# A change to a kernel

A Trainium2 kernel in Tile for eight cores. Each change is traced through the code before it is run; then its result is given, and at the end why.

## The inputs

From the reference program:

~~~python
D_MODEL = 1024
BATCH = 1
SEQ = 512
DEPTH = 1
D_PLE = 256
N_ATTN_HEADS = 8
HEAD_DIM = 64
D_ATTN = N_ATTN_HEADS * HEAD_DIM
N_GMLP_GROUPS = 8
GMLP_GROUP_DIM = 64
D_GMLP = N_GMLP_GROUPS * GMLP_GROUP_DIM
D_MIX = D_ATTN + D_GMLP
D_IN_PROJ = 3 * D_ATTN + 2 * D_GMLP
D_FF = 4 * D_MODEL
MOBA_BLOCK = 256
MOBA_TOPK = 3
Q_CHUNK = 128
GMLP_CHUNK = 128
ROPE_THETA = 500000.0
ROPE_DIM = HEAD_DIM // 4
NORM_EPS = 1e-6
NEG_INF = -1e30
kernel_name = "hymba_moba_gmlp_hybrid_layer"
_drawn_inputs = setup_float32
def setup_float32(seed: int = 0) -> dict:
    key = jax.random.key(0)
    ks = jax.random.split(key, 20)
    f32 = jnp.float32
    def nrm(k, shape, scale):
        return jax.random.normal(k, shape, f32) * scale
    def gain(k, shape):
        return 1.0 + 0.05 * jax.random.normal(k, shape, f32)
    return {
        "x": jax.random.normal(ks[0], (BATCH, SEQ, D_MODEL), f32),
        "p": jax.random.normal(ks[1], (DEPTH, BATCH, SEQ, D_PLE), f32),
        "mix_pre_g": gain(ks[2], (DEPTH, D_MODEL)),
        "w_in": nrm(ks[3], (DEPTH, D_MODEL, D_IN_PROJ), D_MODEL ** -0.5),
        "gmlp_ln_g": gain(ks[4], (DEPTH, D_GMLP)),
        "gmlp_ln_b": nrm(ks[5], (DEPTH, D_GMLP), 0.02),
        "w_s": nrm(ks[6], (DEPTH, N_GMLP_GROUPS, GMLP_CHUNK, GMLP_CHUNK), GMLP_CHUNK ** -0.5),
        "b_s": 1.0 + 0.1 * jax.random.normal(ks[7], (DEPTH, N_GMLP_GROUPS, GMLP_CHUNK), f32),
        "attn_out_g": gain(ks[8], (DEPTH, D_ATTN)),
        "gmlp_out_g": gain(ks[9], (DEPTH, D_GMLP)),
        "w_o": nrm(ks[10], (DEPTH, D_MIX, D_MODEL), D_MIX ** -0.5),
        "mix_post_g": gain(ks[11], (DEPTH, D_MODEL)),
        "mlp_pre_g": gain(ks[12], (DEPTH, D_MODEL)),
        "w_up": nrm(ks[13], (DEPTH, D_MODEL, D_FF), D_MODEL ** -0.5),
        "w_down": nrm(ks[14], (DEPTH, D_FF, D_MODEL), D_FF ** -0.5),
        "mlp_post_g": gain(ks[15], (DEPTH, D_MODEL)),
        "w_ple": nrm(ks[16], (DEPTH, D_PLE, D_MODEL), D_PLE ** -0.5),
        "w_ple_gate": nrm(ks[17], (DEPTH, D_MODEL, D_MODEL), D_MODEL ** -0.5),
        "b_ple_gate": nrm(ks[18], (DEPTH, D_MODEL), 0.02),
        "ple_post_g": gain(ks[19], (DEPTH, D_MODEL)),
    }
def setup_float32(seed=0):
    import zlib
    import numpy as np
    out = dict(_drawn_inputs(seed))
    spreads = {}
    factors = {}
    for name, (base, spread) in spreads.items():
        noise = np.random.default_rng([zlib.crc32(name.encode()), seed]).standard_normal(out[name].shape)
        drawn = base * np.exp(spread * noise) if base else spread * noise
        out[name] = __import__('jax').numpy.asarray(drawn.astype(out[name].dtype))
    for name, factor in factors.items():
        out[name] = (out[name] * factor).astype(out[name].dtype)
    return out
def setup_inputs():
    return {k: jnp.asarray(v).astype(jnp.bfloat16) for k, v in setup_float32(0).items()}
~~~

## The kernel

This version passes the check below.

~~~python
from contextlib import ExitStack
import numpy as np
import ml_dtypes
from concourse import mybir
import concourse.bass as bass
from concourse.masks import make_identity
F32 = mybir.dt.float32
BF = mybir.dt.bfloat16
AF = mybir.ActivationFunctionType
ALU = mybir.AluOpType
AX = mybir.AxisListType
W8 = ("core_a", "core_b", "hbm")
G8 = [list(range(8))]
EPS = 1e-6
NEG = -1e30
def input_shard_spec():
    return {
        "gmlp_ln_g": (None, W8),
        "gmlp_ln_b": (None, W8),
        "w_s": (None, W8, None, None),
        "b_s": (None, W8, None),
        "w_up": (None, None, W8),
        "w_down": (None, W8, None),
    }
def _tables():
    pos = np.arange(512, dtype=np.float32)
    half = 8
    inv = np.float32(500000.0) ** (-np.arange(half, dtype=np.float32) / np.float32(half))
    ang = pos[:, None] * inv[None, :].astype(np.float32)
    cos, sin = np.cos(ang), np.sin(ang)
    c16 = np.concatenate([cos, cos], 1).reshape(4, 128, 16).transpose(1, 0, 2)
    s16 = np.concatenate([-sin, sin], 1).reshape(4, 128, 16).transpose(1, 0, 2)
    i = np.arange(128)
    quad = (i[:, None] % 32 == i[None, :] % 32).astype(np.float32)
    f32 = np.concatenate([c16.reshape(128, 64), s16.reshape(128, 64)], 1).astype(np.float32)
    cmask = np.where(i[None, :] <= i[:, None], 0.0, NEG).astype(np.float32)
    tril_t = (i[:, None] <= i[None, :]).astype(np.float32)
    sel = np.zeros((128, 2, 32), np.float32)
    for r in range(8):
        for k in range(16):
            for m in range(2):
                sel[r * 16 + k, m, m * 16 + k] = 1
    ind = np.zeros((128, 2), np.float32)
    ind[:64, 0] = 1
    ind[64:, 1] = 1
    ones = np.zeros((128, 64), np.float32)
    ones[0] = 1
    qind = np.zeros((128, 128), np.float32)
    for q in range(4):
        qind[q, q * 32:(q + 1) * 32] = 1
    b16 = np.concatenate([cmask, tril_t, sel.reshape(128, 64), ones, ind, qind, quad], 1).astype(ml_dtypes.bfloat16)
    return f32, b16
def kernel(tc, ins, outs):
    nc = tc.nc
    out = outs[0]
    V, S, P, T, SP = nc.vector, nc.scalar, nc.gpsimd, nc.tensor, nc.sync
    f32np, b16np = _tables()
    f32d = nc.inline_tensor(f32np, name="tab_f32")
    b16d = nc.inline_tensor(b16np, name="tab_b16")
    E = mybir.EngineType
    with tc.sbuf_pool(name="sb", bufs=1) as sb, tc.psum_pool(name="ps", bufs=1) as psp:
        def st(shape, dt, name, bufs=1):
            return sb.tile(shape, dt, name=name, bufs=bufs)
        def pa(shape=(128, 512), dt=F32):
            return psp.tile(list(shape), dt, name="pa", tag="pa", bufs=4)
        def pt(shape, dt=BF):
            return psp.tile(list(shape), dt, name="pt", tag="pt", bufs=2)
        def pm(shape, dt=F32):
            return psp.tile(list(shape), dt, name="pm", tag="pm", bufs=1)
        def po(shape, dt=F32):
            return psp.tile(list(shape), dt, name="po", tag="po", bufs=1)
        xs = [st([128, 1024], BF, f"x{c}") for c in range(4)]
        win = st([128, 8, 5, 64], BF, "win")
        ident_t = st([128, 128], BF, "ident")
        cb = st([128, 514], BF, "cb")
        cf = st([128, 128], F32, "cf")
        quad_t = st([128, 128], BF, "quad")
        gx = st([128, 8], BF, "gx")
        gst = st([24, 128], BF, "gst")
        ws = st([128, 128], BF, "ws")
        lng = st([128, 64], BF, "lng")
        lnb = st([128, 64], BF, "lnb")
        bsr = st([1, 128], BF, "bsr")
        G4 = st([4, 2, 256], BF, "G4")
        grow = [st([128, 256], F32 if j == 0 else BF, f"grow{j}") for j in range(4)]
        xmy = [st([128, 256], BF, f"xmy{i}") for i in range(2)]
        psb = st([64, 256], BF, "psb")
        wo = st([128, 8, 1024], BF, "wo")
        wup = st([128, 8, 512], BF, "wup")
        wdn = st([128, 4, 1024], BF, "wdn")
        wple = st([128, 2, 1024], BF, "wple")
        wgt = st([128, 8, 1024], BF, "wgt")
        def load_x(eng, c):
            eng.dma_start(out=xs[c][:], in_=ins["x"][0, c * 128:(c + 1) * 128, :])
        make_identity(nc, ident_t[:])
        load_x(SP, 0)
        load_x(S, 1)
        S.dma_start(out=gx[:], in_=ins["mix_pre_g"][0].rearrange("(p k) -> p k", k=8))
        S.preload_act_table(AF.Gelu)
        pid_s = SP.partition_id()
        w5 = ins["w_in"][0].rearrange("(p kt) (b h d) -> p (kt b) h d", p=128, b=5, h=8)
        for a, b in ((0, 3), (3, 5), (5, 7), (7, 8)):
            SP.dma_start(out=win[:, a:b].rearrange("p k b d -> p (k b) d"),
                         in_=w5[:, a * 5:b * 5, bass.ds(pid_s, 1), :].rearrange("p b o d -> p b (o d)"))
        SP.dma_start(out=cf[:], in_=f32d[:])
        load_x(SP, 2)
        SP.dma_start(out=cb[:], in_=b16d[:, 0:514])
        SP.dma_start(out=ws[:], in_=ins["w_s"][0, 0])
        load_x(SP, 3)
        SP.dma_start(out=lnb[:], in_=ins["gmlp_ln_b"][0:1, :].broadcast_to([128, 64]))
        SP.dma_start(out=bsr[:], in_=ins["b_s"][0, 0:1, :])
        SP.dma_start(out=lng[:], in_=ins["gmlp_ln_g"][0:1, :].broadcast_to([128, 64]))
        def load_misc():
            P.dma_start(out=gst[8:16, 0:64], in_=ins["attn_out_g"][0].rearrange("(k p) -> k p", p=64))
            P.dma_start(out=gst[8:16, 64:128], in_=ins["gmlp_out_g"][0].rearrange("(k p) -> k p", p=64))
            P.dma_start(out=gst[16:24, :], in_=ins["mlp_post_g"][0].rearrange("(k p) -> k p", p=128))
            P.dma_start(out=gst[0:8, :], in_=ins["mlp_pre_g"][0].rearrange("(k p) -> k p", p=128))
            P.dma_start(out=G4[:, 0, :], in_=ins["mix_post_g"][0].rearrange("(q f) -> q f", q=4))
        def load_g4():
            SP.dma_start(out=G4[:, 1, :], in_=ins["b_ple_gate"][0].rearrange("(q f) -> q f", q=4))
        def load_row(j):
            nm_ = ("mix_post_g", "mlp_post_g", "ple_post_g", "b_ple_gate")[j]
            SP.dma_start(out=grow[j][:], in_=ins[nm_][0:1].rearrange("o (q f) -> q o f", q=4).broadcast_to([4, 32, 256]))
        wov = ins["w_o"][0].rearrange("(b r d) n -> b d r n", b=2, d=64)
        def load_wo(b, r):
            SP.dma_start(out=wo[b * 64:(b + 1) * 64, r:r + 2, :], in_=wov[b, :, r:r + 2, :])
        def load_wo1(b, r):
            V.memset(wo[b * 64:(b + 1) * 64, r:r + 2, 0:1], 0.0)
            load_wo(b, r)
        def load_xr(i):
            SP.dma_start(out=xmy[i][:], in_=ins["x"][0, bass.ds(pid_s * 32 + i * 256, 32), :].rearrange("r (q f) -> q r f", q=4))
        wupv = ins["w_up"][0].rearrange("(k p) n -> p k n", p=128)
        wdnv = ins["w_down"][0].rearrange("(k p) n -> p k n", p=128)
        wgtv = ins["w_ple_gate"][0].rearrange("(k p) n -> p k n", p=128)
        def load_wup(k):
            if k < 2:
                V.memset(wup[:, k:k + 2, 0:1], 0.0)
            SP.dma_start(out=wup[:, k:k + 2, :], in_=wupv[:, k:k + 2, :])
        def load_wdn(f):
            V.memset(wdn[:, f, 0:1], 0.0)
            SP.dma_start(out=wdn[:, f, :], in_=wdnv[:, f, :])
        def load_quad():
            SP.dma_start(out=quad_t[:], in_=b16d[:, 514:642])
        def load_psb():
            SP.dma_start(out=psb[:], in_=ins["p"][0, 0].rearrange("(i r) f -> i r f", i=2)[:, bass.ds(pid_s * 32, 32), :])
        def load_ple():
            SP.dma_start(out=wple[:], in_=ins["w_ple"][0].rearrange("(k p) n -> p k n", p=128))
        def load_wgt(k):
            if k not in (2, 5):
                V.memset(wgt[:, k, 0:1], 0.0)
            SP.dma_start(out=wgt[:, k, :], in_=wgtv[:, k, :])
        wz = st([128, 512], BF, "wz")
        V.memset(wz[:], 0.5)
        ident = ident_t[:]
        cmask = cb[:, 0:128]
        trilt = cb[:, 128:256]
        sel = cb[:, 256:320].rearrange("p (m c) -> p m c", m=2)
        ones1 = cb[0:1, 320:384]
        ind = cb[:, 384:386]
        qind = cb[0:4, 386:514]
        C16 = cf[:, 0:64].rearrange("p (c o d) -> p c o d", c=4, o=1)
        S16 = cf[:, 64:128].rearrange("p (c o d) -> p c o d", c=4, o=1)
        quad = quad_t[:]
        nhalf = st([128, 4], F32, "nhalf")
        V.memset(nhalf[:], -0.5)
        epst = st([128, 1], F32, "epst")
        P.memset(epst[:], EPS)
        H = range(2)
        st_src = [st([128, 2, 6], F32, f"st_src{i}") for i in H]
        st_all = [st([128, 8, 2, 6], F32, f"st_all{i}") for i in H]
        mixT = [st([128, 256], BF, f"mixT{i}") for i in H]
        mixA = [st([128, 8, 32], BF, f"mixA{i}") for i in H]
        hTm = {(i, g): st([128, 4, 32], BF, f"hTm{i}{g}") for i in H for g in (0, 1)}
        hTk = {(i, g): ((0, 2), (2, 4)) if g == 0 else ((0, 4),) for i in H for g in (0, 1)}
        hTa = {(i, g, a): st([128, 8, b - a, 32], BF, f"hTa{i}{g}{a}") for (i, g), ks in hTk.items() for a, b in ks}
        part = [st([128, 1024], BF, f"part{m}") for m in range(4)]
        pall = [st([128, 1024], BF, f"pall{m}") for m in range(4)]
        ob = [st([128, 256], BF, f"ob{i}") for i in H]
        oall = [st([128, 8, 256], BF, f"oall{i}") for i in H]
        opieces = {i: tuple((q * 32, q * 32 + 32) for q in range(4)) for i in H}
        xbufs = [[t[:] for t in st_all + mixA + [t for (i, g, a), t in hTa.items() if i == 0]],
              [t[:] for (i, g, a), t in hTa.items() if i == 1] + [t[:] for t in pall[0:3]] + [pall[3][:, 0:512], pall[3][:, 512:1024]],
              [oall[i][a:b] for i in H for a, b in opieces[i]]]
        with tc.manual_schedule(engines={E.PE, E.DVE, E.Activation, E.SP, E.Pool}), ExitStack() as stack, nc.allow_low_precision(reason="the quarter sums feed a bf16 matmul; each is summed in float32 and rounded once"):
            coll = {}
            def exchange(bufs):
                stack.close()
                coll["cc"] = stack.enter_context(tc.collective(replica_groups=G8, shared_outs=bufs, sems=len(bufs)))
                coll["sems"] = iter(coll["cc"].sems)
            class cc:
                @staticmethod
                def wait_inc(*a, **k):
                    return coll["cc"].wait_inc(*a, **k)
            exchange(xbufs[0])
            def bcast(dst, src, **kw):
                sm = next(coll["sems"])
                inc = coll["cc"].remote_dma_broadcast_einops(dst, src, remote_sem=sm, **kw)
                return sm, inc
            def warm(n, wp=None):
                if wp is None:
                    wp = pa()[:]
                for _ in range(n):
                    T.matmul(wp, lhsT=wz[:, 0:wp.shape[0]], rhs=wz[:, 0:wp.shape[1]], start=True, stop=True)
            def v2(name, w=1, dt=F32):
                return [st([128, w], dt, f"{name}{i}") for i in H]
            ssx = v2("ssx", 2)
            ms = v2("ms", 2)
            rx = v2("rx", 2)
            A = [st([128, 2, 320], BF, f"A{i}") for i in H]
            qkT = [st([64, 2, 256], BF, f"qkT{i}") for i in H]
            uT = [st([128, 256], BF, f"uT{i}") for i in H]
            xT = [st([128, 8, 128], BF, f"xT{c}") for c in range(4)]
            gT = st([128, 24], F32, "gT")
            gTb = st([128, 8, 32], BF, "gTb")
            pj = {}
            tpx = {}
            def x_sq(c, eng):
                jk = st([128, 1024], BF, "jk", bufs=2)
                acc = ssx[c // 2][:, c % 2:c % 2 + 1]
                if eng is S:
                    S.activation(jk[:], xs[c][:], AF.Square, accum_out=acc)
                else:
                    eng.scalar_tensor_tensor(jk[:], xs[c][:], 1.0, xs[c][:], ALU.mult, ALU.mult, accum_out=acc)
            def x_tr(c):
                if c >= 2:
                    t = pa([128, 8, 128], BF)
                    tpx[c] = [t[:, 0:4], t[:, 4:8]]
                else:
                    tpx[c] = [f([128, 4, 128], BF)[:] for f in ((pt, pt), (pa, po))[c]]
                for k in range(8):
                    T.transpose(tpx[c][k // 4][:, k % 4, :], xs[c][:].rearrange("s (p k) -> s k p", k=8)[:, k, :], ident)
            def x_cp(c, a, b):
                if c >= 2:
                    V.tensor_copy(xT[c][:, a:b, :], tpx[c][a // 4])
                    return
                V.tensor_tensor(xT[c][:, a:b, :], tpx[c][a // 4],
                                gx[:, a:b].rearrange("p (k o) -> p k o", o=1).broadcast_to([128, b - a, 128]), ALU.mult)
            gxf = st([128, 8], F32, "gxf")
            win2 = st([128, 8, 320], BF, "win2")
            def fold(k):
                (V if k < 6 else P).tensor_scalar(win2[:, k, :], win[:, k].rearrange("p b d -> p (b d)"), gxf[:, k:k + 1], None, ALU.mult)
            def x_r(i):
                V.tensor_scalar(ms[i][:], ssx[i][:], 1.0 / 1024, EPS, ALU.mult, ALU.add)
                P.tensor_tensor(rx[i][:], ms[i][:], nhalf[:, 0:2], ALU.pow)
            def x_r1(c):
                i, j = c // 2, slice(c % 2, c % 2 + 1)
                V.tensor_scalar(ms[i][:, j], ssx[i][:, j], 1.0 / 1024, EPS, ALU.mult, ALU.add)
                P.tensor_tensor(rx[i][:, j], ms[i][:, j], nhalf[:, 0:1], ALU.pow)
            def proj(ks, cs):
                for k in ks:
                    for c in cs:
                        T.matmul(pj[c][:], lhsT=xT[c][:, k, :], rhs=win[:, k].rearrange("p b d -> p (b d)") if c < 2 else win2[:, k, :],
                                 start=(k == 0), stop=(k == 7))
            def evac(c):
                i, j = c // 2, slice(c % 2, c % 2 + 1)
                if i == 1:
                    S.activation(A[i][:, c % 2, 0:192], pj[c][:, 0:192], AF.Copy, scale=rx[i][:, j])
                    return
                V.tensor_scalar(A[i][:, c % 2, 0:128], pj[c][:, 0:128], rx[i][:, j], None, ALU.mult)
            def evac_v(c):
                S.activation(A[c // 2][:, c % 2, 128:192], pj[c][:, 128:192], AF.Copy, scale=rx[c // 2][:, c % 2:c % 2 + 1])
            def gelu(c):
                S.activation(A[c // 2][:, c % 2, 192:320], pj[c][:, 192:320], AF.Gelu, scale=rx[c // 2][:, c % 2:c % 2 + 1])
            rp = {}
            def rope(i):
                qk = A[i][:, :, 0:128].rearrange("p c (b d) -> p c b d", b=2)
                t1 = st([128, 2, 2, 16], F32, "t1", bufs=2)
                t2 = st([128, 2, 2, 16], F32, "t2", bufs=2)
                cs = slice(2 * i, 2 * i + 2)
                V.tensor_tensor(t1[:], qk[:, :, :, 0:16], C16[:, cs].broadcast_to([128, 2, 2, 16]), ALU.mult)
                V.tensor_tensor(t2[:, :, :, 0:8], qk[:, :, :, 8:16], S16[:, cs, :, 0:8].broadcast_to([128, 2, 2, 8]), ALU.mult)
                V.tensor_tensor(t2[:, :, :, 8:16], qk[:, :, :, 0:8], S16[:, cs, :, 8:16].broadcast_to([128, 2, 2, 8]), ALU.mult)
                rp[i] = (qk, t1, t2)
            def rope_b(i):
                qk, t1, t2 = rp[i]
                V.tensor_tensor(qk[:, :, :, 0:16], t1[:], t2[:], ALU.add)
            def stats(i):
                for j in H:
                    V.bn_stats(st_src[i][:, j, :], A[i][:, j, 256:320])
                sm, inc = bcast(st_all[i][:].rearrange("p r c s -> p r (c s)"), st_src[i][:].rearrange("p c s -> p (c s)"),
                                repeat="R p f -> S p R f")
                cc.wait_inc(sm, inc, acquire=[st_all[i][:]])
            qkp = {}
            def qk_tr(i):
                qps = pt([64, 2, 2, 128])
                for j in H:
                    for b in H:
                        T.transpose(qps[:, b, j, :], A[i][:, j, b * 64:(b + 1) * 64], ident)
                qkp[i] = qps
            def qk_cp(i):
                qps = qkp[i]
                if i == 1:
                    S.activation(qkT[i][:, 0, :], qps[:, 0].rearrange("p j d -> p (j d)"), AF.Copy, scale=0.125)
                    S.copy(qkT[i][:, 1, :], qps[:, 1].rearrange("p j d -> p (j d)"))
                    return
                V.tensor_scalar(qkT[i][:, 0, :], qps[:, 0].rearrange("p j d -> p (j d)"), 0.125, None, ALU.mult)
                V.tensor_copy(qkT[i][:, 1, :], qps[:, 1].rearrange("p j d -> p (j d)"))
            for i in H:
                P.memset(uT[i][0:64, :], 1.0)
            utp = {}
            def u_tr(i):
                ups = pt([128, 2, 128])
                for j in H:
                    T.transpose(ups[64:128, j, :], A[i][:, j, 192:256], ident)
                utp[i] = ups
            def u_cp(i):
                S.copy(uT[i][64:128, :], utp[i][64:128].rearrange("p j d -> p (j d)"))
            sps = {}
            def scores(c):
                sp = sps[c] = pa()
                qT = qkT[c // 2][:, 0, (c % 2) * 128:(c % 2 + 1) * 128]
                lo = 0
                if c >= 2:
                    T.matmul(sp[:, 0:256], lhsT=qT, rhs=qkT[0][:, 1, :], start=True, stop=False)
                    lo = 256
                n = (c + 1) * 128
                T.matmul(sp[:, lo:n], lhsT=qT, rhs=qkT[c // 2][:, 1, 0:n - lo], start=(c < 2), stop=False)
                T.matmul(sp[:, c * 128:n], lhsT=ident, rhs=cmask, start=False, stop=True)
            prs = [st([128, 512], BF, f"pr{c}") for c in range(4)]
            pTs = [st([128, 4, 128], BF, f"pT{c}") for c in range(4)]
            nms = [st([128, 1], F32, f"nms{c}") for c in range(4)]
            rss = [st([128, 1], F32, f"rss{c}") for c in range(4)]
            ris = [st([128, 1], F32, f"ris{c}") for c in range(4)]
            def mx(c):
                V.tensor_reduce(nms[c][:], sps[c][:, 0:(c + 1) * 128], AX.X, ALU.max, negate=True)
            def ex(c):
                n = (c + 1) * 128
                S.activation(prs[c][:, 0:n], sps[c][:, 0:n], AF.Exp, bias=nms[c][:, 0:1], accum_out=rss[c][:])
            def psr(c):
                V.reciprocal(ris[c][:], rss[c][:])
            def psc(c):
                n = (c + 1) * 128
                V.tensor_scalar(prs[c][:, 0:n], prs[c][:, 0:n], ris[c][:, 0:1], None, ALU.mult)
            ppp = {}
            def ptr(c):
                pps = pt([128, 4, 128])
                for k in range(c + 1):
                    T.transpose(pps[:, k, :], prs[c][:, k * 128:(k + 1) * 128], ident)
                ppp[c] = pps
            def pcp(c, cp):
                cp(pTs[c][:, 0:c + 1, :], ppp[c][:, 0:c + 1, :])
            psM = {}
            wsT = st([128, 128], BF, "wsT")
            def ws_prep():
                wsT_ps = pt([128, 128])
                T.transpose(wsT_ps[:], ws[:], ident)
                V.tensor_tensor(wsT[:], wsT_ps[:], trilt, ALU.mult)
            def g_bias(i):
                psM[i] = po([128, 256])
                w2 = wsT[:].rearrange("p (o t) -> p o t", o=1).broadcast_to([128, 2, 128])
                b2 = bsr[:].rearrange("p (o t) -> p o t", o=1).broadcast_to([1, 2, 128])
                if i == 0:
                    T.matmul(psM[i][64:128, :], lhsT=lnb[:], rhs=w2, start=True, stop=False)
                T.matmul(psM[i][64:128, :], lhsT=ones1, rhs=b2, start=(i == 1), stop=False)
            def pv(c):
                j = c % 2
                for k in range(c + 1):
                    T.matmul(psM[c // 2][0:64, j * 128:(j + 1) * 128], lhsT=A[k // 2][:, k % 2, 128:192], rhs=pTs[c][:, k, :], start=(k == 0), stop=(k == c))
            mv = [st([128, 2, 2], F32, f"mv{i}") for i in H]
            lv, rl = v2("lv", 2), v2("rl", 2)
            vn = [st([128, 2, 64], BF, f"vn{i}") for i in H]
            vg = [st([128, 2, 64], BF, f"vg{i}") for i in H]
            def aggr(i):
                for j in H:
                    V.bn_aggr(mv[i][:, j, :], st_all[i][:, :, j, :])
            def aggr2(i):
                V.tensor_scalar(lv[i][:], mv[i][:, :, 1], EPS, None, ALU.add)
                P.tensor_tensor(rl[i][:], lv[i][:], nhalf[:, 0:2], ALU.pow)
            def ln_apply(i, js=H):
                for j in js:
                    V.tensor_scalar(vn[i][:, j, :], A[i][:, j, 256:320], mv[i][:, j, 0:1], rl[i][:, j:j + 1], ALU.subtract, ALU.mult)
            def ln_gain(i):
                V.tensor_tensor(vg[i][:], vn[i][:], lng[:].rearrange("p (o d) -> p o d", o=1).broadcast_to([128, 2, 64]), ALU.mult)
                if i == 1:
                    V.tensor_tensor(vg[i][:], vg[i][:], lnb[:].rearrange("p (o d) -> p o d", o=1).broadcast_to([128, 2, 64]), ALU.add)
            def g_mm(i):
                for j in H:
                    T.matmul(psM[i][64:128, j * 128:(j + 1) * 128], lhsT=vg[i][:, j, :], rhs=wsT[:], start=False, stop=(j == 1))
            def mix_out(i):
                V.tensor_tensor(mixT[i][:], psM[i][:], uT[i][:], ALU.mult)
                sm, inc = bcast(mixA[i][:], mixT[i][:].rearrange("p (s f) -> p s f", s=8), rearrange="R p S f -> S p R f")
                cc.wait_inc(sm, inc, acquire=[mixA[i][:]])
            def gains():
                gT_ps2 = pt([128, 24])
                T.transpose(gT_ps2[:], gst[:], ident[0:24, 0:24])
                S.copy(gT[:], gT_ps2[:])
                P.tensor_copy(gTb[:], gT[:, 8:16].rearrange("p (r o) -> p r o", o=1).broadcast_to([128, 8, 32]))
            def rows0():
                gp = pt([128, 256], F32)
                T.matmul(gp[:], lhsT=qind, rhs=G4[:, 0, :], start=True, stop=True)
                S.copy(grow[0][:], gp[:])
            mixG = [st([128, 8, 32], BF, f"mixG{i}") for i in H]
            sq = [st([128, 8, 32], BF, f"sq{i}") for i in H]
            mrag, rag = v2("mrag", 2), v2("rag", 2)
            ragc = st([128, 1], F32, "ragc")
            psA, psB = {}, {}
            o1, o, og, h1 = v2("o1_", 256), v2("o_", 256), v2("og_", 256), v2("h1_", 256)
            ogb = [st([128, 256], BF, "ogb")]
            rd = st([128, 128], BF, "rd")
            h1b = st([128, 256], BF, "h1b")
            h1T = [st([128, 4, 32], BF, f"h1T{j}") for j in H]
            ss1, m1, r1 = v2("ss1_", 1, BF), v2("m1_"), v2("r1_")
            ss2 = st([128, 2], BF, "ss2")
            t2_, e2 = [st([128, 2], F32, n) for n in ("tt2", "e2")]
            jq = st([128, 256], BF, "jq")
            jv = st([128, 256], BF, "jv")
            def quad_sum(ss, n=1, alloc=pm):
                pp = alloc([128, n], F32)
                T.matmul(pp[:], lhsT=quad, rhs=ss, start=True, stop=True)
                return pp
            htp = {}
            def wo_a(i):
                if i == 0:
                    V.tensor_tensor(sq[i][:], mixA[i][:], mixA[i][:], ALU.mult)
                else:
                    S.activation(sq[i][:], mixA[i][:], AF.Square)
                V.tensor_tensor(mixG[i][:], mixA[i][:], gTb[:], ALU.mult)
            rpp = {}
            def wo_stat(i):
                rps = rpp[i] = pm([128, 2])
                for r in range(8):
                    for q in range(4):
                        T.matmul(rps[q * 32:(q + 1) * 32, :], lhsT=sq[i][:, r, :], rhs=ind, start=(r == 0), stop=(r == 7))
            def wo_rag(i):
                V.tensor_scalar(mrag[i][:], rpp[i][:], 1.0 / 512, EPS, ALU.mult, ALU.add)
                P.tensor_tensor(rag[i][:], mrag[i][:], nhalf[:, 0:2], ALU.pow)
            def wo_mm(i, rs=range(8)):
                if 0 in rs:
                    psA[i], psB[i] = pa([128, 256]), pa([128, 256])
                for r in rs:
                    for q in range(4):
                        for b, ps in ((0, psA[i]), (1, psB[i])):
                            T.matmul(ps[q * 32:(q + 1) * 32, :], lhsT=mixG[i][b * 64:(b + 1) * 64, r, :],
                                     rhs=wo[b * 64:(b + 1) * 64, r, q * 256:(q + 1) * 256], start=(r == 0), stop=(r == 7))
            def wo_b(i):
                if i == 0:
                    S.copy(ragc[:], rag[i][:, 0:1])
                S.activation(o1[i][:], psA[i][:], AF.Copy, scale=rag[i][:, 0:1])
                V.scalar_tensor_tensor(o[i][:], psB[i][:], rag[i][:, 1:2], o1[i][:], ALU.mult, ALU.add)
                if i == 0:
                    ple_tr()
                    ple_cp()
                V.scalar_tensor_tensor(jv[:], o[i][:], 1.0, o[i][:], ALU.mult, ALU.mult, accum_out=ss1[i][:])
                P.tensor_tensor((ogb if i == 0 else og)[i][:], o[i][:], grow[0][:], ALU.mult)
            def wo_c(i):
                pp = quad_sum(ss1[i][:])
                if i == 1:
                    S.activation(m1[i][:], pp[:], AF.Ln, scale=1.0 / 1024, bias=epst[:, 0:1])
                    S.activation(r1[i][:], m1[i][:], AF.Exp, scale=-0.5)
                    return
                V.tensor_scalar(m1[i][:], pp[:], 1.0 / 1024, EPS, ALU.mult, ALU.add)
                P.tensor_tensor(r1[i][:], m1[i][:], nhalf[:, 0:1], ALU.pow)
            def wo_x():
                hp = pa([128, 2, 4, 32])
                htp[0] = [hp[:, j] for j in H]
            def wo_d1(i):
                if i == 1:
                    V.scalar_tensor_tensor(h1b[:], og[i][:], r1[i][:, 0:1], xmy[i][:], ALU.mult, ALU.add)
                    htp[i] = [pt([128, 4, 32])[:] for j in H]
                    for j in H:
                        T.transpose(htp[i][j].rearrange("p q i -> p (q i)"), h1b[:, j * 128:(j + 1) * 128], ident)
                    return
                V.tensor_scalar(rd[:], ident, r1[i][:, 0:1], None, ALU.mult)
                P.tensor_tensor(og[i][:], o[i][:], grow[0][:], ALU.mult)
                for j in H:
                    hp = htp[i][j].rearrange("p q i -> p (q i)")
                    c = slice(j * 128, (j + 1) * 128)
                    T.matmul(hp, lhsT=xmy[i][:, c], rhs=ident, start=True, stop=False)
                    T.matmul(hp, lhsT=ogb[i][:, c], rhs=rd[:], start=False, stop=True)
            def wo_d2(i):
                hps = htp[i]
                if i == 1:
                    S.copy(h1T[1][:], hps[1])
                for g in H:
                    sent = []
                    for a, b in hTk[i, g]:
                        V.tensor_tensor(hTm[i, g][:, a:b], hps[g][:, a:b],
                                        gT[:, 0:8].rearrange("p (q j o) -> p j q o", j=2, o=1)[:, g, a:b].broadcast_to([128, b - a, 32]), ALU.mult)
                        sent.append(bcast(hTa[i, g, a][:].rearrange("p r k i -> p r (k i)"), hTm[i, g][:, a:b].rearrange("p k i -> p (k i)"), repeat="R p f -> S p R f"))
                    for (a, b), (sm, inc) in zip(hTk[i, g], sent):
                        cc.wait_inc(sm, inc, acquire=[hTa[i, g, a][:]])
                if i == 1:
                    S.copy(h1T[0][:], hps[0])
            def h1_a(i):
                V.scalar_tensor_tensor(h1[i][:], og[i][:], r1[i][:, 0:1], xmy[i][:], ALU.mult, ALU.add)
                V.scalar_tensor_tensor(jv[:], h1[i][:], 1.0, h1[i][:], ALU.mult, ALU.mult, accum_out=ss2[:, i:i + 1])
            def h1_b():
                pp = quad_sum(ss2[:], 2)
                V.tensor_scalar(t2_[:], pp[:], 1.0 / 1024, EPS, ALU.mult, ALU.add)
                V.scalar_tensor_tensor(e2[:], t2_[:], EPS, t2_[:], ALU.mult, ALU.mult)
            ple = v2("ple_", 256)
            pTt = st([128, 2, 64], BF, "pTt")
            ffT = st([128, 4, 4, 8, 16], BF, "ffT")
            plt = {}
            def ple_tr():
                ppt = pt([128, 2, 64])
                for k in range(2):
                    T.transpose(ppt[:, k, :], psb[:, k * 128:(k + 1) * 128], ident[0:64, 0:64])
                plt[2] = ppt
            def ple_cp():
                V.tensor_copy(pTt[:], plt[2][:])
            def ple_proj(i):
                plp = pa([128, 256])
                for k in range(2):
                    for q in range(4):
                        T.matmul(plp[q * 32:(q + 1) * 32, :], lhsT=pTt[:, k, i * 32:(i + 1) * 32], rhs=wple[:, k, q * 256:(q + 1) * 256],
                                 start=(k == 0), stop=(k == 1))
                plt[i] = plp
            def ple_ev(i):
                S.activation(ple[i][:], plt[i][:], AF.Copy, scale=0.5)
            upp = {}
            def up_mm(i, f, gs=(0, 1), ks=range(4)):
                if 0 in gs and 0 in ks:
                    upp[(i, f)] = pa([128, 256])
                ups = upp[(i, f)]
                for g in gs:
                    for k in ks:
                        a = max(a for a, _ in hTk[i, g] if a <= k)
                        T.matmul(ups[:], lhsT=wup[:, k * 2 + g, f * 128:(f + 1) * 128], rhs=hTa[i, g, a][:, :, k - a, :],
                                 start=(g == 0 and k == 0), stop=(g == 1 and k == 3))
            def up_ev(i, f):
                ups = upp[(i, f)]
                rl1 = st([128, 256], F32, "relu", bufs=2)
                S.activation(rl1[:], ups[:], AF.Relu)
                rv = rl1[:].rearrange("p (r m k) -> p m r k", r=8, m=2)
                V.tensor_tensor(ffT[:, f, i * 2:i * 2 + 2], rv, rv, ALU.mult)
            def up(i, f):
                up_mm(i, f)
                up_ev(i, f)
            dnp = {}
            def dn_mm(m, h, a=0, b=512, fs=range(4)):
                if 0 in fs:
                    dnp[(m, h, a)] = pa([128, b - a])
                dn = dnp[(m, h, a)]
                for f in fs:
                    T.matmul(dn[:], lhsT=ffT[:, f, m].rearrange("p r k -> p (r k)"),
                             rhs=wdn[:, f, h * 512 + a:h * 512 + b], start=(f == 0), stop=(f == 3))
            def dn_ev(m, h, a=0, b=512, cp=None):
                (cp or (V.tensor_copy if h == 0 else S.copy))(part[m][:, h * 512 + a:h * 512 + b], dnp[(m, h, a)][:])
            def down(m, h):
                dn_mm(m, h)
                dn_ev(m, h)
            def send(m, a=0, b=1024):
                sm, inc = bcast(pall[m][:, a:b], part[m][:, a:b], rearrange="R (S i) f -> S (R i) f")
                cc.wait_inc(sm, inc, acquire=[pall[m][:, a:b]])
            yps, zps, yTp, zcp = {}, {}, {}, {}
            yg, h2, th, t4, tg = v2("yg_", 256), v2("h2_", 256), v2("th_", 256), v2("t4_", 256), v2("tg_", 256)
            zh, zc = v2("zh_", 256), v2("zc_", 256)
            yT = [st([128, 8, 32], BF, f"yT{i}") for i in H]
            ss3, m3, s3, ss4, m4, r4 = v2("ss3_", 1, BF), v2("m3_"), v2("s3_"), v2("ss4_", 2, BF), v2("m4_"), v2("r4_")
            def gate_mm(zp, lT, first, ks=range(8)):
                for k in ks:
                    for q in range(4):
                        T.matmul(zp[q * 32:(q + 1) * 32, :], lhsT=lT[:, k, :], rhs=wgt[:, k, q * 256:(q + 1) * 256],
                                 start=(first and k == 0), stop=(k == 7))
            def z_h(i):
                zp = pa([128, 256])
                for j in (1, 0):
                    for k in range(4):
                        for q in range(4):
                            T.matmul(zp[q * 32:(q + 1) * 32, :], lhsT=h1T[j][:, k, :], rhs=wgt[:, k * 2 + j, q * 256:(q + 1) * 256],
                                     start=(j == 1 and k == 0), stop=(j == 0 and k == 3))
                V.tensor_tensor(zh[i][:], zp[:], grow[3][:], ALU.add)
            def y_tr(i, mm, g):
                if mm == 0:
                    yTp[(i, g)] = (po, pm)[g]([128, 4, 32])
                for k in range(4):
                    T.matmul(yTp[(i, g)][:, k, mm * 16:(mm + 1) * 16], lhsT=pall[i * 2 + mm][:, (g * 4 + k) * 128:(g * 4 + k + 1) * 128],
                             rhs=sel[:, mm, mm * 16:(mm + 1) * 16], start=True, stop=True)
            def y_row(i, mm):
                if mm == 0:
                    yps[i] = pt([128, 256], F32)
                for q in range(4):
                    T.matmul(yps[i][q * 32:(q + 1) * 32, :], lhsT=sel[:, mm, :], rhs=pall[i * 2 + mm][:, q * 256:(q + 1) * 256],
                             start=(mm == 0), stop=(mm == 1))
            def y_ev(i, g):
                V.tensor_tensor(yT[i][:, g * 4:g * 4 + 4], yTp[(i, g)][:],
                                gT[:, 16 + g * 4:20 + g * 4].rearrange("p (k o) -> p k o", o=1).broadcast_to([128, 4, 32]), ALU.mult)
            def y_gate(i, ks=range(8)):
                if 0 in ks:
                    zcp[i] = pa([128, 256])
                gate_mm(zcp[i], yT[i], True, ks)
            def y_sq(i):
                S.activation(jq[:], yps[i][:], AF.Square, accum_out=ss3[i][:])
            ypp = {}
            def y_norm1(i):
                ypp[i] = quad_sum(ss3[i][:], 1, pa)
            def y_norm1b(i):
                V.tensor_scalar(m3[i][:], ypp[i][:], 1.0 / 1024, e2[:, i:i + 1], ALU.mult, ALU.add)
                P.tensor_tensor(s3[i][:], m3[i][:], nhalf[:, 0:1], ALU.pow)
            def y_norm2(i):
                V.tensor_tensor(yg[i][:], yps[i][:], grow[1][:], ALU.mult)
            def y_h2(i):
                V.scalar_tensor_tensor(h2[i][:], yg[i][:], s3[i][:, 0:1], h1[i][:], ALU.mult, ALU.add)
            def y_norm(i):
                y_norm1(i)
                y_norm1b(i)
                y_norm2(i)
            h2b = st([128, 256], BF, "h2b")
            h2T = st([128, 8, 32], BF, "h2T")
            def h2_a():
                V.scalar_tensor_tensor(h2b[:], yg[0][:], s3[0][:, 0:1], h1[0][:], ALU.mult, ALU.add)
            def h2_b1():
                hps = pt([128, 2, 4, 32])
                for j in range(2):
                    T.transpose(hps[:, j].rearrange("p q i -> p (q i)"), h2b[:, j * 128:(j + 1) * 128], ident)
                htp[2] = hps
            def h2_b2():
                hps = htp[2]
                V.tensor_copy(h2T[:].rearrange("p (q j) i -> p q j i", j=2), hps[:].rearrange("p j q i -> p q j i"))
            def h2_c():
                V.scalar_tensor_tensor(h2[0][:], yg[0][:], s3[0][:, 0:1], h1[0][:], ALU.mult, ALU.add)
            def gate0(h):
                zp = zcp[0, h] = pa([128, 128])
                T.matmul(zp[:], lhsT=qind, rhs=G4[:, 1, h * 128:(h + 1) * 128], start=True, stop=False)
                for k in range(8):
                    for q in range(4):
                        T.matmul(zp[q * 32:(q + 1) * 32, :], lhsT=h2T[:, k, :],
                                 rhs=wgt[:, k, q * 256 + h * 128:q * 256 + (h + 1) * 128], start=False, stop=(k == 7))
            def p_sig1a(i, h):
                c = slice(h * 128, (h + 1) * 128)
                V.scalar_tensor_tensor(zc[i][:, c], zcp[i][:, c], s3[i][:, 0:1], zh[i][:, c], ALU.mult, ALU.add)
            def p_sig1(i, h):
                c = slice(h * 128, (h + 1) * 128)
                S.activation(th[i][:, c], zcp[i, h][:] if i == 0 else zc[i][:, c], AF.Tanh, scale=0.5)
                V.scalar_tensor_tensor(t4[i][:, c], th[i][:, c], 1.0, ple[i][:, c], ALU.add, ALU.mult)
            def p_sig3(i, h):
                c = slice(h * 128, (h + 1) * 128)
                V.scalar_tensor_tensor(jv[:, c], t4[i][:, c], 1.0, t4[i][:, c], ALU.mult, ALU.mult, accum_out=ss4[i][:, h:h + 1])
            def p_sig2(i):
                V.tensor_tensor(tg[i][:], t4[i][:], grow[2][:], ALU.mult)
            fpp = {}
            gate = st([128, 1], BF, "gate")
            def p_fin1(i, h):
                if h == 0:
                    fpp[i] = pt([128, 1], F32)
                pp = fpp[i]
                T.matmul(pp[:], lhsT=quad, rhs=ss4[i][:, h:h + 1], start=(h == 0), stop=(h == 1))
            def p_r(i):
                pp = fpp[i]
                if i == 0:
                    V.tensor_scalar(m4[i][:], pp[:], 1.0 / 1024, EPS, ALU.mult, ALU.add)
                    P.tensor_tensor(r4[i][:], m4[i][:], nhalf[:, 0:1], ALU.pow)
                else:
                    S.activation(m4[i][:], pp[:], AF.Ln, scale=1.0 / 1024, bias=epst[:, 0:1])
                    S.activation(r4[i][:], m4[i][:], AF.Exp, scale=-0.5)
            def store(i, q, eng):
                ov = out[0].rearrange("(i R r) (q f) -> i q r R f", R=8, i=2, q=4)
                eng.dma_start(out=ov[i, q], in_=oall[i][q * 32:(q + 1) * 32])
            def p_fin2(i):
                V.scalar_tensor_tensor(ob[i][:], tg[i][:], r4[i][:, 0:1], h2[i][:], ALU.mult, ALU.add)
                sent = []
                for a, b in opieces[i]:
                    sent.append(bcast(oall[i][a:b], ob[i][a:b], repeat="R p f -> S p R f"))
                if i == 1:
                    S.copy(gate[:], ob[1][:, 0:1])
                    store(0, 3, S)
                for (a, b), (sm, inc) in zip(opieces[i], sent):
                    cc.wait_inc(sm, inc, acquire=[oall[i][a:b]])
                    q = a // 32
                    if i == 1 or q < 3:
                        store(i, q, SP if q % 2 == 0 or i == 0 else S)
            pj[0], pj[1] = pa([128, 320]), pa([128, 320])
            wq = pm([128, 512])
            warm(5, wq[:])
            load_misc()
            x_sq(0, S)
            x_tr(0)
            x_sq(1, S)
            x_cp(0, 0, 4)
            x_cp(0, 4, 8)
            x_r(0)
            x_tr(1)
            proj(range(3), [0])
            x_cp(1, 0, 4)
            x_cp(1, 4, 8)
            V.tensor_copy(gxf[:], gx[:])
            for k in range(8):
                fold(k)
            proj(range(3), [1])
            for ks in ((3, 4), (5, 6), (7,)):
                proj(ks, [0])
                proj(ks, [1])
            warm(2, wq[:])
            load_wo1(0, 0)
            evac(0)
            evac(1)
            gelu(0)
            gelu(1)
            evac_v(0)
            evac_v(1)
            S.preload_act_table_set("natural_log_exp_and_others")
            x_tr(2)
            rope(0)
            load_wo1(1, 0)
            rope_b(0)
            load_wo1(0, 2)
            stats(0)
            load_wo1(1, 2)
            ws_prep()
            qk_tr(0)
            u_tr(0)
            u_cp(0)
            qk_cp(0)
            load_wo1(0, 4)
            warm(1, wq[:])
            scores(0)
            scores(1)
            x_cp(2, 0, 4)
            aggr(0)
            mx(0)
            load_wo1(1, 4)
            aggr2(0)
            ex(0)
            mx(1)
            load_wo1(0, 6)
            ex(1)
            pj[2], pj[3] = pa([128, 320]), pa([128, 320])
            gains()
            rows0()
            x_tr(3)
            g_bias(0)
            x_sq(2, S)
            x_sq(3, S)
            psr(0)
            psc(0)
            ptr(0)
            ln_apply(0, (0,))
            psr(1)
            psc(1)
            ln_apply(0, (1,))
            proj(range(1), [2])
            pcp(0, V.tensor_copy)
            ln_gain(0)
            ptr(1)
            proj(range(1, 2), [2])
            pcp(1, V.tensor_copy)
            S.preload_act_table(AF.Gelu)
            pv(0)
            g_mm(0)
            proj(range(2, 3), [2])
            pv(1)
            x_cp(2, 4, 8)
            x_r1(2)
            load_wo1(1, 6)
            mix_out(0)
            load_wup(0)
            load_psb()
            load_quad()
            load_ple()
            load_xr(0)
            load_wup(2)
            load_xr(1)
            proj(range(3, 5), [2])
            x_r1(3)
            x_cp(3, 0, 4)
            x_cp(3, 4, 8)
            proj(range(5, 8), [2])
            proj(range(4), [3])
            evac(2)
            gelu(2)
            wo_a(0)
            load_wup(4)
            load_wup(6)
            wo_stat(0)
            wo_rag(0)
            wo_mm(0)
            proj(range(4, 8), [3])
            wo_b(0)
            evac(3)
            gelu(3)
            S.preload_act_table_set("natural_log_exp_and_others")
            rope(1)
            g_bias(1)
            warm(2)
            wo_c(0)
            ple_proj(0)
            rope_b(1)
            stats(1)
            qk_tr(1)
            u_tr(1)
            qk_cp(1)
            u_cp(1)
            wo_x()
            wo_d1(0)
            ple_proj(1)
            wo_d2(0)
            load_wdn(0)
            load_wdn(1)
            ple_ev(0)
            ple_ev(1)
            scores(2)
            scores(3)
            mx(2)
            load_wdn(2)
            ex(2)
            aggr(1)
            mx(3)
            load_wdn(3)
            ex(3)
            aggr2(1)
            up_mm(0, 0, (0,), (0, 1))
            up_mm(0, 1, (0,), (0, 1))
            up_mm(0, 0, (0,), (2, 3))
            up_mm(0, 1, (0,), (2, 3))
            psr(2)
            psc(2)
            psr(3)
            psc(3)
            load_wgt(0)
            up_mm(0, 0, (1,))
            ptr(2)
            up_mm(0, 1, (1,))
            pcp(2, S.copy)
            ptr(3)
            ln_apply(1)
            pcp(3, S.copy)
            ln_gain(1)
            up_ev(0, 0)
            up_mm(0, 2, (0,))
            pv(2)
            pv(3)
            g_mm(1)
            up_mm(0, 2, (1,))
            mix_out(1)
            load_wgt(1)
            load_g4()
            load_wgt(2)
            up_ev(0, 1)
            up_ev(0, 2)
            load_wgt(3)
            up_mm(0, 3)
            dn_mm(0, 0, fs=(0, 1))
            wo_a(1)
            load_wgt(4)
            load_wgt(5)
            wo_mm(1, (0, 1))
            wo_stat(1)
            wo_rag(1)
            up_ev(0, 3)
            load_wgt(6)
            load_wgt(7)
            load_row(3)
            wo_mm(1, range(2, 8))
            wo_b(1)
            load_row(1)
            load_row(2)
            dn_mm(0, 0, fs=(2, 3))
            dn_ev(0, 0, cp=S.copy)
            dn_mm(0, 1)
            dn_mm(1, 0, fs=(0,))
            wo_c(1)
            dn_ev(0, 1, cp=S.copy)
            dn_mm(1, 0, fs=(1, 2, 3))
            dn_mm(1, 1, fs=(0, 1))
            wo_d1(1)
            exchange(xbufs[1])
            wo_d2(1)
            send(0)
            dn_ev(1, 0)
            dn_mm(1, 1, fs=(2, 3))
            dn_ev(1, 1)
            send(1)
            h1_a(0)
            h1_a(1)
            z_h(1)
            up_mm(1, 0, (0,), (0, 1))
            up_mm(1, 1, (0,), (0, 1))
            up_mm(1, 0, (0,), (2, 3))
            up_mm(1, 1, (0,), (2, 3))
            up_mm(1, 0, (1,))
            up_ev(1, 0)
            up_mm(1, 1, (1,))
            up_ev(1, 1)
            up_mm(1, 2)
            h1_b()
            up_ev(1, 2)
            up(1, 3)
            y_row(0, 0)
            y_row(0, 1)
            y_sq(0)
            down(2, 0)
            y_norm(0)
            down(2, 1)
            S.preload_act_table(AF.Tanh)
            send(2)
            h2_a()
            dn_mm(3, 0)
            h2_b1()
            dn_ev(3, 0)
            h2_b2()
            send(3, 0, 512)
            dn_mm(3, 1, 0, 256)
            dn_mm(3, 1, 256, 512)
            dn_ev(3, 1, 0, 256, V.tensor_copy)
            dn_ev(3, 1, 256, 512, S.copy)
            send(3, 512, 1024)
            exchange(xbufs[2])
            h2_c()
            gate0(0)
            p_sig1(0, 0)
            p_sig3(0, 0)
            gate0(1)
            p_sig1(0, 1)
            p_sig3(0, 1)
            y_tr(1, 0, 0)
            y_tr(1, 0, 1)
            y_row(1, 0)
            y_tr(1, 1, 0)
            y_ev(1, 0)
            y_row(1, 1)
            y_sq(1)
            p_fin1(0, 0)
            y_tr(1, 1, 1)
            y_ev(1, 1)
            p_fin1(0, 1)
            y_gate(1, range(2))
            p_r(0)
            p_sig2(0)
            y_norm1(1)
            y_norm1b(1)
            y_norm2(1)
            y_gate(1, range(2, 8))
            p_fin2(0)
            p_sig1a(1, 0)
            p_sig1a(1, 1)
            p_sig1(1, 0)
            p_sig1(1, 1)
            S.preload_act_table_set("natural_log_exp_and_others")
            p_sig3(1, 0)
            p_fin1(1, 0)
            p_sig3(1, 1)
            p_fin1(1, 1)
            y_h2(1)
            p_sig2(1)
            p_r(1)
            p_fin2(1)
~~~

## The check

Each version is built for the chip and then run in the instruction-level simulator with its race detector on. The run must end, and the outputs must be finite and agree with the reference within bounds. A version can fail by a data race, a semaphore race, a deadlock, NaN or inf, wrong values, a read of memory that it has not written, or a refusal by the build. The simulator fills memory that was never written with NaN and refuses most reads of bytes that still belong to an earlier tile. Tile gives a tile its slot at its first write; tiles of one tag take their slots in the order in which the code first writes them, while other ready work may be reordered; a deadlock over slots is found when the kernel is built. The race detector takes semaphore waits and drains, with what follows from them, as order. Queue order serves between TensorE's matmuls and transposes, except in the row-tile case below; on another engine it does not order a compute instruction's write after an earlier compute instruction's read, whatever the distance. It also counts as data races, when nothing orders them, two engines on one PSUM bank and 32-partition quadrant, reads included; two matmuls from different row tiles of one tiling mode into one bank and quadrant; and two Pool instructions in which different Q7 cores both read or both write the same 16 partitions, the cores being counted from each operand's start partition. A wait on an engine's compute instruction covers its earlier compute instructions. Most reads of SBUF or PSUM bytes last written under another tensor's name are refused, padding included.

## Change 1, to the kernel above

~~~diff
--- before.py
+++ after.py
@@ -451,8 +451,7 @@
                 V.tensor_scalar(m1[i][:], pp[:], 1.0 / 1024, EPS, ALU.mult, ALU.add)
                 P.tensor_tensor(r1[i][:], m1[i][:], nhalf[:, 0:1], ALU.pow)
             def wo_x():
-                hp = pa([128, 2, 4, 32])
-                htp[0] = [hp[:, j] for j in H]
+                htp[0] = [f([128, 4, 32])[:] for f in (pa, pm)]
             def wo_d1(i):
                 if i == 1:
                     V.scalar_tensor_tensor(h1b[:], og[i][:], r1[i][:, 0:1], xmy[i][:], ALU.mult, ALU.add)
@@ -462,11 +461,11 @@
                     return
                 V.tensor_scalar(rd[:], ident, r1[i][:, 0:1], None, ALU.mult)
                 P.tensor_tensor(og[i][:], o[i][:], grow[0][:], ALU.mult)
+                hps = [hp.rearrange("p q i -> p (q i)") for hp in htp[i]]
                 for j in H:
-                    hp = htp[i][j].rearrange("p q i -> p (q i)")
-                    c = slice(j * 128, (j + 1) * 128)
-                    T.matmul(hp, lhsT=xmy[i][:, c], rhs=ident, start=True, stop=False)
-                    T.matmul(hp, lhsT=ogb[i][:, c], rhs=rd[:], start=False, stop=True)
+                    T.matmul(hps[j], lhsT=xmy[i][:, j * 128:(j + 1) * 128], rhs=ident, start=True, stop=False)
+                for j in H:
+                    T.matmul(hps[j], lhsT=ogb[i][:, j * 128:(j + 1) * 128], rhs=rd[:], start=False, stop=True)
             def wo_d2(i):
                 hps = htp[i]
                 if i == 1:
@@ -750,7 +749,6 @@
             load_ple()
             load_xr(0)
             load_wup(2)
-            load_xr(1)
             proj(range(3, 5), [2])
             x_r1(3)
             x_cp(3, 0, 4)
@@ -797,6 +795,7 @@
             aggr(1)
             mx(3)
             load_wdn(3)
+            load_xr(1)
             ex(3)
             aggr2(1)
             up_mm(0, 0, (0,), (0, 1))
~~~

### Trace

1. Hunks in order.
 - `wo_x` now takes two float32 tiles, one of tag `pa` and one of tag `pm`, each [128,4,32], in place of one `pa` tile [128,2,4,32].
 - `wo_d1(0)` builds both flattened views, issues both `xmy` matmuls, then both `rd` matmuls.
 - `load_xr(1)` leaves its place after `load_wup(2)`.
 - `load_xr(1)` reappears after `load_wdn(3)`, before `ex(3)`.

2. Shapes and types. `f([128, 4, 32])[:]` passes the shape to `pa` and `pm`, whose defaults give F32. Each element is an AP [128,4,32], 512 bytes per partition, inside one 2 KiB bank. `hp.rearrange("p q i -> p (q i)")` gives [128,128]. With `lhsT=xmy[0][:, 0:128]` (K=128, M=128) and `rhs=ident` (N=128), the output is [128,128]; j=1 takes columns 128:256. `wo_d2` slices `hps[g][:, a:b]`: g=0 has (0,2) and (2,4), g=1 has (0,4), all on the middle axis of 4. The i=1 branch returns before the new list and builds its own `htp[1]` from `pt`. Nothing is malformed.

3. Does interleaving two open groups lose a partial sum? The order is j=0 start, j=1 start, j=0 add, j=1 add. The Trainium skill on PSUM says a starting matmul clears the written-bits over its whole 2 KiB bank in the quadrants written, so in a single bank the j=1 start would have cleared j=0's bits and its second matmul would overwrite. Here `for f in (pa, pm)` puts the halves into different tags, hence different live banks. The j=1 start clears only the `pm` bank. Each bank receives start, then accumulate: xmyᵀ plus ogbᵀ scaled by r1. The suspicion ends at that tuple.

4. Bank count: 4 `pa`, 2 `pt`, 1 `pm`, 1 `po` make 8, unchanged.

5. Can the single `pm` slot deadlock? Its tiles near here, by first write: `rps` of `wo_stat(0)`, read by `wo_rag(0)`; `pp` of `wo_c(0)`, read by `V.tensor_scalar(m1[i][:], pp[:], ...)`; the new tile, written in `wo_d1(0)`; then `rps` of `wo_stat(1)`. The `pp` reader is issued on VectorE before `rope_b(1)`, and depends only on the quad matmul. The new tile's last reader is the g=1 `V.tensor_tensor` in `wo_d2(0)`, issued before `scores(2)`, far ahead of `wo_stat(1)`. TensorE's next `pm` write thus waits for a reader that needs nothing later on TensorE.

6. Within `wo_d1(0)`, `rd` needs `r1[0]`, from VectorE then Pool, neither awaiting the new matmuls. `ogb[0]` is written by Pool in `wo_b(0)`. Both second matmuls have their operands, and VectorE reaches `wo_d2` only after issuing `rd`. No cycle.

7. `pa` rotation: `wo_x` still takes exactly one `pa` tile, between those of `ple_proj(0)` and `ple_proj(1)`. Its first write in `wo_d1(0)` precedes `ple_proj(1)`'s matmuls. Its readers are now only the g=0 ones, so it frees no later than before. `scores(2)` and `scores(3)` follow `ple_ev`. Closed.

8. PSUM collisions: VectorE reads the `pa` half while TensorE may already run `ple_proj(1)`, in another `pa` bank. The `pm` half has one TensorE writer and VectorE as sole reader, ordered by the tile dependency. All matmuls use 128 contraction rows, so row tiles do not differ.

9. Moved load. Who reads `xmy[1]`? `wo_d1(1)` (`xmy[i][:]` in `h1b`) and `h1_a(1)`. Both come after `wo_b(1)`, well after the new position; `wo_d1(0)` and the new list use `xmy[0]`, still loaded at `load_xr(0)`. The tile dependency makes the reader wait for the load's completion. The register `pid_s` is SP's own and the offset `pid_s * 32 + 256` reaches at most 480, rows to 512, within x.

10. Could the moved DMA block SP? Just ahead is `load_wdn(3)`, which waits for a VectorE memset of `wdn[:, 3, 0:1]` placed after `mx(3)`. `mx(3)` needs `scores(3)`, which needs `qkT[1]`; none of these needs `xmy[1]`. The load writes a tile with no earlier reader, so it adds no wait for a reader. The next loads, `load_wgt(0)` onward, have an ordinary issuer ahead of them. It is also ahead of `exchange(xbufs[1])`, and it is not a buffer of any exchange.

11. Weighing: no fault found. The riskiest new access is the j=1 start issued while j=0's group is open; `for f in (pa, pm)` closes it by separate banks. The late `xmy[1]` load is still ahead of `wo_d1(1)`. A pass is forecast.

Verdict before the run: it passes the check (chance of passing: 92 in 100).

### Result

The version passed the check.

## Why change 1 passed

A near version deadlocked:

~~~text
concourse.bass_interp.DeadlockException: Deadlock detected!
Tile po_691 (needed by I-695, InstMatmult from kernel.py::466) is waiting for a slot of tag 'po' (without tag= or offset=, a tile's tag is its name) of pool 'ps' (bufs=1); all of that tag's slots are held by po_656.
If the tiles on a line above must be live at the same time, raise bufs= for their tag or give some of them another tag.
Core 0, ins I-696, InstMatmult from kernel.py::468 deadlocked waiting for instruction I-695, InstMatmult from kernel.py::466 to start in instruction I-696
[cut]
~~~

From that version to this one:

~~~diff
--- before.py
+++ after.py
@@ -452,5 +452,5 @@
                 P.tensor_tensor(r1[i][:], m1[i][:], nhalf[:, 0:1], ALU.pow)
             def wo_x():
-                htp[0] = [f([128, 4, 32])[:] for f in (pa, po)]
+                htp[0] = [f([128, 4, 32])[:] for f in (pa, pm)]
             def wo_d1(i):
                 if i == 1:
~~~

The place that could most easily have broken is the second half's tile in `htp[0] = [f([128, 4, 32])[:] for f in (pa, pm)]`, because tags `pm` and `po` have one slot each.

The near version took `po`, and its message says all slots of `po` are held by `po_656`. The message does not name the tile's author; likely it is `psM[1]`, taken by `g_bias(1)` before `wo_d1(0)`. Its last reader is `mix_out(1)`, which needs `pv(2)`, `pv(3)` and `g_mm(1)`. TensorE issues those after `wo_d1(0)`, whose matmul I-695 waits for the slot, so the cycle closes.

With `pm`, the previous tile is `pp` of `wo_c(0)`. Its only reader, `V.tensor_scalar(m1[i][:], pp[:], 1.0 / 1024, EPS, ALU.mult, ALU.add)`, is issued earlier and needs no later TensorE work. The new tile's reader in `wo_d2(0)` precedes `wo_stat(1)`, the next `pm` user.

The deciding rule comes from the message: a tile waits while its tag's slots are held. The separate bank also keeps the interleaved groups apart: by the Trainium skill's PSUM page, a starting matmul clears written-bits over its whole bank in the written quadrants.

On a chip. No chip run of this version is shown, and a pass in the simulator leaves that open.

The trace in hindsight. The forecast was right. Step 5 decided it: it listed the `pm` tiles in order and showed the slot freed by a VectorE read that needs no later TensorE instruction, which is what the `po` choice lacks.

Step 8, "All matmuls use 128 contraction rows", is false kernel-wide: `scores` contracts 64 and `ones1` in `g_bias` contracts 1. It holds for the new tiles and `ple_proj`. Step 9, "the new list use `xmy[0]`", is false: the list flattens `htp[i]`; the matmuls read `xmy[0]`.

The pass settles the doubts of steps 5, 7 and 10 about slots and the moved load, in the check. Step 3's single-bank loss is not run.

To carry over. When a tile moves to a one-slot PSUM tag, find the tag's current holder and check that its last reader needs nothing that the same engine issues after the new tile's first write.
